# Start-up loads and tap set-up of phase 0, and the schedule of the first chunk's expert rows and of chunk 2's convolution in phase 1

A Trainium2 kernel in raw Bass, reviewed for correctness before it was run.

## The reference

~~~python
import jax, jax.numpy as jnp
from jax import lax
import numpy as np
D_MODEL = 1024
BATCH = 1
SEQ = 1024
DEPTH = 1
MIX_WIDTH = D_MODEL
ATTN_HEADS = 8
HEAD_DIM = 64
ATTN_WIDTH = ATTN_HEADS * HEAD_DIM
CONV_WIDTH = MIX_WIDTH - ATTN_WIDTH
CONV_KERNEL = 31
IN_COLS = 3 * ATTN_WIDTH + 2 * CONV_WIDTH
Q_BLOCK = 128
PEER_HEADS = 8
PEER_KEY_DIM = 128
PEER_HALF = PEER_KEY_DIM // 2
N_KEYS = 128
N_EXPERTS = N_KEYS * N_KEYS
PEER_TOPK = 16
PEER_CHUNK = 128
EPS = 1e-6
kernel_name = "hymba_sbattn_conformer_peer"
def rms_norm(x, g):
    xf = x.astype(jnp.float32)
    y = xf * lax.rsqrt(jnp.mean(xf * xf, axis=-1, keepdims=True) + EPS)
    return (y * g.astype(jnp.float32)).astype(x.dtype)
def layer_norm(x, g, b):
    xf = x.astype(jnp.float32)
    mu = jnp.mean(xf, axis=-1, keepdims=True)
    xc = xf - mu
    var = jnp.mean(xc * xc, axis=-1, keepdims=True)
    y = xc * lax.rsqrt(var + EPS) * g.astype(jnp.float32) + b.astype(jnp.float32)
    return y.astype(x.dtype)
def stick_breaking_attention(q, k, v):
    B, H, S, hd = q.shape
    qf, kf, vf = q.astype(jnp.float32), k.astype(jnp.float32), v.astype(jnp.float32)
    scale = hd ** -0.5
    key_pos = jnp.arange(S)
    n_blocks = S // Q_BLOCK
    def block(i):
        start = i * Q_BLOCK
        qb = lax.dynamic_slice_in_dim(qf, start, Q_BLOCK, axis=2)
        z = jnp.einsum('bhqd,bhkd->bhqk', qb, kf) * scale
        q_pos = start + jnp.arange(Q_BLOCK)
        mask = key_pos[None, :] < q_pos[:, None]
        log_keep = jnp.where(mask, jax.nn.log_sigmoid(-z), 0.0)
        later = lax.cumsum(log_keep, axis=3, reverse=True) - log_keep
        att = jnp.where(mask, jnp.exp(jax.nn.log_sigmoid(z) + later), 0.0)
        return jnp.einsum('bhqk,bhkd->bhqd', att, vf)
    out = lax.map(block, jnp.arange(n_blocks))
    out = out.transpose(1, 2, 0, 3, 4).reshape(B, H, S, hd)
    return out.astype(q.dtype)
def conformer_conv(u, conv_w, conv_b, ln_g, ln_b):
    a, gate = jnp.split(u, 2, axis=-1)
    h = a * jax.nn.sigmoid(gate)
    h = lax.conv_general_dilated(
        h, conv_w[:, None, :], window_strides=(1,),
        padding=[(CONV_KERNEL - 1, 0)],
        dimension_numbers=('NWC', 'WIO', 'NWC'),
        feature_group_count=CONV_WIDTH) + conv_b
    h = layer_norm(h, ln_g, ln_b)
    return jax.nn.silu(h)
def hybrid_mixer(x, norm_g, w_in, q_norm_g, k_norm_g, attn_out_g, conv_w, conv_b,
                 conv_ln_g, conv_ln_b, w_out):
    B, S, _ = x.shape
    xn = rms_norm(x, norm_g)
    proj = jnp.einsum('bsd,de->bse', xn, w_in)
    q, k, v, c = jnp.split(proj, [ATTN_WIDTH, 2 * ATTN_WIDTH, 3 * ATTN_WIDTH], axis=-1)
    q = rms_norm(q.reshape(B, S, ATTN_HEADS, HEAD_DIM), q_norm_g).transpose(0, 2, 1, 3)
    k = rms_norm(k.reshape(B, S, ATTN_HEADS, HEAD_DIM), k_norm_g).transpose(0, 2, 1, 3)
    v = v.reshape(B, S, ATTN_HEADS, HEAD_DIM).transpose(0, 2, 1, 3)
    o_attn = stick_breaking_attention(q, k, v).transpose(0, 2, 1, 3).reshape(B, S, ATTN_WIDTH)
    o_attn = rms_norm(o_attn, attn_out_g)
    o_conv = conformer_conv(c, conv_w, conv_b, conv_ln_g, conv_ln_b)
    mixed = jnp.concatenate([o_attn, o_conv], axis=-1)
    return x + jnp.einsum('bse,ed->bsd', mixed, w_out)
def peer_ffn(xn, wq, sub_k1, sub_k2, u_tab, v_tab):
    B, S, D = xn.shape
    xt = xn.reshape(-1, PEER_CHUNK, D)
    k1 = sub_k1.astype(jnp.float32)
    k2 = sub_k2.astype(jnp.float32)
    def chunk(xc):
        qh = jnp.einsum('cd,de->ce', xc, wq).reshape(-1, PEER_HEADS, PEER_KEY_DIM).astype(jnp.float32)
        s1 = jnp.einsum('chd,hnd->chn', qh[..., :PEER_HALF], k1)
        s2 = jnp.einsum('chd,hnd->chn', qh[..., PEER_HALF:], k2)
        v1, i1 = lax.top_k(s1, PEER_TOPK)
        v2, i2 = lax.top_k(s2, PEER_TOPK)
        cand = (v1[..., :, None] + v2[..., None, :]).reshape(-1, PEER_HEADS, PEER_TOPK * PEER_TOPK)
        cidx = (i1[..., :, None] * N_KEYS + i2[..., None, :]).reshape(-1, PEER_HEADS, PEER_TOPK * PEER_TOPK)
        top_s, pos = lax.top_k(cand, PEER_TOPK)
        experts = jnp.take_along_axis(cidx, pos, axis=-1)
        gates = jax.nn.softmax(top_s, axis=-1)
        u_sel = u_tab[experts]
        act = jax.nn.gelu(jnp.einsum('chkd,cd->chk', u_sel, xc).astype(jnp.float32), approximate=False)
        w = (gates * act).astype(xc.dtype)
        v_sel = v_tab[experts]
        return jnp.einsum('chk,chkd->cd', w, v_sel)
    y = lax.map(chunk, xt)
    return y.reshape(B, S, D)
def setup_inputs(seed: int = 0) -> dict:
    key = jax.random.key(seed)
    ks = jax.random.split(key, 16)
    f32 = jnp.float32
    n = lambda k, shape, s: (jax.random.normal(k, shape, f32) * s)
    gain = lambda k, shape: 1.0 + 0.01 * jax.random.normal(k, shape, f32)
    return {
        "x": jax.random.normal(ks[0], (BATCH, SEQ, D_MODEL), f32),
        "norm_mix_g": gain(ks[1], (DEPTH, D_MODEL)),
        "w_in": n(ks[2], (DEPTH, D_MODEL, IN_COLS), D_MODEL ** -0.5),
        "q_norm_g": gain(ks[3], (DEPTH, HEAD_DIM)),
        "k_norm_g": gain(ks[4], (DEPTH, HEAD_DIM)),
        "attn_out_g": gain(ks[5], (DEPTH, ATTN_WIDTH)),
        "conv_w": n(ks[6], (DEPTH, CONV_KERNEL, CONV_WIDTH), CONV_KERNEL ** -0.5),
        "conv_b": n(ks[7], (DEPTH, CONV_WIDTH), 0.01),
        "conv_ln_g": gain(ks[8], (DEPTH, CONV_WIDTH)),
        "conv_ln_b": n(ks[9], (DEPTH, CONV_WIDTH), 0.01),
        "w_out": n(ks[10], (DEPTH, MIX_WIDTH, D_MODEL), MIX_WIDTH ** -0.5),
        "norm_ffn_g": gain(ks[11], (DEPTH, D_MODEL)),
        "peer_wq": n(ks[12], (DEPTH, D_MODEL, PEER_HEADS * PEER_KEY_DIM), D_MODEL ** -0.5),
        "peer_k1": n(ks[13], (DEPTH, PEER_HEADS, N_KEYS, PEER_HALF), PEER_HALF ** -0.5),
        "peer_k2": n(ks[14], (DEPTH, PEER_HEADS, N_KEYS, PEER_HALF), PEER_HALF ** -0.5),
        "peer_u": n(jax.random.fold_in(ks[15], 0), (DEPTH, N_EXPERTS, D_MODEL), D_MODEL ** -0.5),
        "peer_v": n(jax.random.fold_in(ks[15], 1), (DEPTH, N_EXPERTS, D_MODEL), PEER_HEADS ** -0.5),
    }
def reference(x, norm_mix_g, w_in, q_norm_g, k_norm_g, attn_out_g, conv_w, conv_b,
              conv_ln_g, conv_ln_b, w_out, norm_ffn_g, peer_wq, peer_k1, peer_k2,
              peer_u, peer_v):
    h = x
    for l in range(DEPTH):
        h = hybrid_mixer(h, norm_mix_g[l], w_in[l], q_norm_g[l], k_norm_g[l], attn_out_g[l],
                         conv_w[l], conv_b[l], conv_ln_g[l], conv_ln_b[l], w_out[l])
        h = h + peer_ffn(rms_norm(h, norm_ffn_g[l]), peer_wq[l], peer_k1[l], peer_k2[l],
                         peer_u[l], peer_v[l])
    return h
_drawn_inputs = setup_inputs
def setup_inputs(seed=0):
    import zlib
    import numpy as np
    out = dict(_drawn_inputs(seed))
    spreads = {}
    factors = {'norm_mix_g': 3.718,
     'q_norm_g': 6.516,
     'k_norm_g': 7.229,
     'attn_out_g': 23.767,
     'conv_b': 13.901,
     'conv_ln_g': 33.823,
     'conv_ln_b': 34.447,
     'norm_ffn_g': 21.361}
    for name, (base, spread) in spreads.items():
        noise = np.random.default_rng([zlib.crc32(name.encode()), seed]).standard_normal(out[name].shape)
        drawn = base * np.exp(spread * noise) if base else spread * noise
        out[name] = __import__('jax').numpy.asarray(drawn.astype(out[name].dtype))
    for name, factor in factors.items():
        out[name] = (out[name] * factor).astype(out[name].dtype)
    return out
~~~

## The kernel before

This version passed the check below.

Parts that the change does not touch are left out, as marked.

~~~python
import numpy as np
import concourse.bass as bass
from concourse import mybir
F32 = mybir.dt.float32
BF16 = mybir.dt.bfloat16
I32 = mybir.dt.int32
U32 = mybir.dt.uint32
ALU = mybir.AluOpType
ACT = mybir.ActivationFunctionType
AXX = mybir.AxisListType.X
P = 128
SEQ, D = 1024, 1024
CHUNKS = SEQ // P
KT_D = D // P
HEADS, HD = 8, 64
AW = HEADS * HD
CW = D - AW
AB = AW // P
CB = CW // P
TAPS = 31
HALO = TAPS - 1
COLS = 3 * AW + 2 * CW
BANK = 512
PH, TOPK, NKEYS = 8, 16, 128
HALF = 64
ROWS = PH * TOPK
EPS = 1e-6
NEG = -1.0e30
LOWEST = -3.0e38
RING = {"u": 6, "v": 7}
EARLY = 6 * TOPK
AHEAD = EARLY // TOPK
EARLY_RING = 8
LAG = 20
SLOTS = ROWS
DIAGS = 8
SPREAD = TOPK + 1
ADD_H = (LAG + 4, LAG + 8)
FULL, STUB = 4, 4
WIDE = FULL * TOPK
CANDS = WIDE + (TOPK - FULL) * STUB
ATT0, ATT_STEP = 0, 5
ATT_SOFT, ATT_SUM, ATT_EXP = 2, 4, 5
ATT_T0, ATT_T1, ATT_USE = 6, 7, 8
ATT_END = ATT0 + ATT_STEP * (HEADS - 1) + ATT_USE
UNITS = 2 * HEADS
LEAD = 7
OWN_TAPS = 8
CONV_T, LN_STAT, LN_SCALE, CONV_BACK = (ATT_END + n for n in (-1, 0, 2, 3))
O_MEAN, O_NORM, O_T = (ATT_END + n for n in (1, 2, 3))
MIX, MIX_SLOTS = ATT_END + 6, 16
H_ADD, H_MEAN, H_NORM, H_T = (MIX + MIX_SLOTS + n for n in (0, 1, 3, 4))
QUERY, QUERY_SLOTS = H_T + 2, 18
QUERIED = (QUERY + QUERY_SLOTS // 2 + 1, QUERY + QUERY_SLOTS + 1)
SCORE = (QUERIED[0] + 1, QUERIED[0] + 2, QUERIED[1] + 1, QUERIED[1] + 2)
SEARCH = tuple(SCORE[1] + 1 + 2 * n for n in range(5)) + tuple(SCORE[3] + 1 + 2 * n for n in range(5))
CAND = SEARCH[-1] + 1
BEST = tuple(CAND + 3 + n for n in range(10))
SHIFT, SPLIT, LOOK = BEST[-1] + 1, BEST[-1] + 1, BEST[-1] + 2
LOOKS = 8
EXPERTS = LOOK + LOOKS
GATES = EXPERTS + 1
FRONT_SLOTS = GATES + 1
EARLY_TAPS = range(TAPS - OWN_TAPS)
TAP_SLOTS = ([ATT_END + 5 + n * (SEARCH[0] - ATT_END - 5) // len(EARLY_TAPS) for n in EARLY_TAPS]
             + [ATT0 + ATT_SUM + 2 + ATT_STEP * n for n in range(OWN_TAPS)])
SECOND_TAPS = [3 + 2 * n for n in EARLY_TAPS]
KEY_HALVES = 2 * PH
assert len(TAP_SLOTS) == TAPS and TAP_SLOTS[-1] < CONV_T and FRONT_SLOTS <= SLOTS
def spread(view, dims):
    return bass.AP(view.tensor, view.offset, [list(view.ap[0])] + [list(d) for d in dims])
def row_of(c, e):
    return ROWS * c + e
def hold(eng, sem, value, passed):
    eng.wait_ge(sem, value)
    eng.sem_inc(passed, 1)
def later(i):
# ... lines 78 to 92 left out
def build(nc, x, norm_mix_g, w_in, q_norm_g, k_norm_g, attn_out_g, conv_w, conv_b, conv_ln_g,
          conv_ln_b, w_out, norm_ffn_g, peer_wq, peer_k1, peer_k2, peer_u, peer_v, out):
    keep = Map(nc, nc.sbuf_base)
    ident = keep.tile("ident", [P, P], F32)
    ident_b = keep.tile("ident_b", [P, P], BF16)
    mask = keep.tile("mask", [P, P], BF16)
    kT = keep.tile("kT", [P, AB, SEQ], F32)
    vals = keep.tile("vals", [P, CHUNKS, AW], F32)
    keys_T = keep.tile("keys_T", [P, PH, NKEYS], F32)
    NVEC = KT_D + 4 * CB + 2
    vec = keep.tile("vec", [P, NVEC], F32)
    counting = keep.tile("counting", [P, TOPK, PH], BF16)
    taps = keep.tile("taps", [P, CB, TAPS], F32)
    w_kept = keep.tile("w_kept", [P, KT_D, D], F32)
    actT = keep.tile("actT", [P, KT_D, P], F32)
    qT = keep.tile("qT", [P, AB, P], F32)
    conv_in = keep.tile("conv_in", [P, CB, HALO + P], F32)
    acc = keep.tile("acc", [P, CB, P], F32)
    h_res = keep.tile("h_res", [P, D], F32)
    g_ffn = keep.tile("g_ffn", [P, D], F32)
    hn_next = keep.tile("hn_next", [P, D], F32)
    stat = keep.tile("stat", [P, 8], F32)
    gate_sum = keep.tile("gate_sum", [P, 2, PH], F32)
    experts = [keep.tile(f"experts{n}", [P, ROWS], I32) for n in range(2)]
    gates = [keep.tile(f"gates{n}", [P, ROWS], F32) for n in range(2)]
    dots = keep.tile("dots", [P, ROWS], F32)
    late = Map(nc, keep.at)
    wo_sb = late.tile("wo_sb", [P, KT_D, D], F32)
    wq_sb = late.tile("wq_sb", [P, KT_D, D], F32)
    log_keep = [late.tile(f"log_keep{n}", [P, SEQ], F32) for n in range(2)]
    relu_z = [late.tile(f"relu_z{n}", [P, SEQ], F32) for n in range(2)]
    top_v = late.tile("top_v", [P, PH, 2, TOPK], F32)
    top_i = late.tile("top_i", [P, PH, 2, TOPK], U32)
    best_v = late.tile("best_v", [P, PH, TOPK], F32)
    best_i = late.tile("best_i", [P, PH, TOPK], U32)
# ... lines 128 to 134 left out
    qT_spill = nc.dram_tensor("qT_spill", [CHUNKS, P, AW], F32, kind="Internal").ap()
    hT_spill = nc.dram_tensor("hT_spill", [P, CB, HALO + SEQ], F32, kind="Internal").ap()
    psum = nc.alloc_psum_tensor("psum", [P, 8, BANK], F32)
    S = Shared()
# ... lines 139 to 153 left out
    S.row_in = {kind: [nc.alloc_semaphore(f"{kind}_in{n}") for n in range(RING[kind])] for kind in "uv"}
    S.early_in = [nc.alloc_semaphore(f"early_in{n}") for n in range(EARLY_RING)]
    S.dotted = nc.alloc_semaphore("dotted")
    W = Scratch(log_keep[1][:, :].rearrange("p (h t) -> p h t", t=P), log_keep[0][:, 0:PH * CANDS],
                [r[:, :] for r in relu_z], top_v, top_i, best_v, best_i)
    S.q_in = nc.alloc_semaphore("q_in")
    S.c_in = nc.alloc_semaphore("c_in")
    S.wo_loaded = nc.alloc_semaphore("wo_loaded")
    S.tapped = nc.alloc_semaphore("tapped")
    S.conv_T = nc.alloc_semaphore("conv_T")
    S.bn_done = nc.alloc_semaphore("bn_done")
    S.ln_done = nc.alloc_semaphore("ln_done")
    S.ln_eps = nc.alloc_semaphore("ln_eps")
    S.ln_rooted = nc.alloc_semaphore("ln_rooted")
    S.ln_recip = nc.alloc_semaphore("ln_recip")
    S.cn_done = nc.alloc_semaphore("cn_done")
    S.cT_ready = nc.alloc_semaphore("cT_ready")
    S.swished = nc.alloc_semaphore("swished")
    S.z_ready = nc.alloc_semaphore("z_ready")
    S.abs_done = nc.alloc_semaphore("abs_done")
    S.exp_done = nc.alloc_semaphore("exp_done")
    S.ln_done1 = nc.alloc_semaphore("ln_done1")
    S.relu_done = nc.alloc_semaphore("relu_done")
    S.summed = nc.alloc_semaphore("summed")
    S.stick = nc.alloc_semaphore("stick")
    S.att_done = nc.alloc_semaphore("att_done")
    S.att_T = nc.alloc_semaphore("att_T")
    S.att_copied = nc.alloc_semaphore("att_copied")
    S.attended = nc.alloc_semaphore("attended")
    S.o_squared = nc.alloc_semaphore("o_squared")
    S.o_meaned = nc.alloc_semaphore("o_meaned")
    S.o_rooted = nc.alloc_semaphore("o_rooted")
    S.o_recip = nc.alloc_semaphore("o_recip")
    S.o_normed = nc.alloc_semaphore("o_normed")
    S.o_T = nc.alloc_semaphore("o_T")
    S.o_copied = nc.alloc_semaphore("o_copied")
    S.wq_loaded = nc.alloc_semaphore("wq_loaded")
    S.wq_first = nc.alloc_semaphore("wq_first")
    S.g_loaded = nc.alloc_semaphore("g_loaded")
    S.x_in = nc.alloc_semaphore("x_in")
    S.mixed = nc.alloc_semaphore("mixed")
    S.h_done = nc.alloc_semaphore("h_done")
    S.h_squared = nc.alloc_semaphore("h_squared")
    S.h_meaned = nc.alloc_semaphore("h_meaned")
    S.h_rooted = nc.alloc_semaphore("h_rooted")
    S.h_recip = nc.alloc_semaphore("h_recip")
    S.h_normed = nc.alloc_semaphore("h_normed")
    S.h_T = nc.alloc_semaphore("h_T")
    S.h_copied = nc.alloc_semaphore("h_copied")
    S.queried = nc.alloc_semaphore("queried")
    S.queries_copied = nc.alloc_semaphore("queries_copied")
    S.scored = nc.alloc_semaphore("scored")
    S.top8 = nc.alloc_semaphore("top8")
    S.index8 = nc.alloc_semaphore("index8")
    S.replaced = nc.alloc_semaphore("replaced")
    S.top16 = nc.alloc_semaphore("top16")
    S.index16 = nc.alloc_semaphore("index16")
    S.top_floated = nc.alloc_semaphore("top_floated")
    S.cand_done = nc.alloc_semaphore("cand_done")
    S.best8 = nc.alloc_semaphore("best8")
    S.bindex8 = nc.alloc_semaphore("bindex8")
    S.breplaced = nc.alloc_semaphore("breplaced")
    S.best16 = nc.alloc_semaphore("best16")
    S.bindex16 = nc.alloc_semaphore("bindex16")
    S.split = nc.alloc_semaphore("split")
    S.split_i = nc.alloc_semaphore("split_i")
    S.split_t = nc.alloc_semaphore("split_t")
    S.split_j = nc.alloc_semaphore("split_j")
    S.matched = nc.alloc_semaphore("matched")
    S.picked = nc.alloc_semaphore("picked")
    S.folded = nc.alloc_semaphore("folded")
    S.looked = nc.alloc_semaphore("looked")
    S.experts_done = nc.alloc_semaphore("experts_done")
    S.g_shifted = nc.alloc_semaphore("g_shifted")
    S.g_exped = nc.alloc_semaphore("g_exped")
    S.g_summed = nc.alloc_semaphore("g_summed")
    S.g_recip = nc.alloc_semaphore("g_recip")
    S.gates_done = nc.alloc_semaphore("gates_done")
    S.taken = nc.alloc_semaphore("taken")
    S.row_added = nc.alloc_semaphore("row_added")
    S.weighted = nc.alloc_semaphore("weighted")
    S.dve_passed = nc.alloc_semaphore("dve_passed")
# ... lines 236 to 243 left out
def phase0(block, nc, S, base, psum, ident, ident_b, mask, kT, vals, keys_T, w_kept, wo_sb, wq_sb, actT, qT,
# ... lines 245 to 248 left out
    GROUPS = COLS // BANK
    Q, K, V, A, G = range(GROUPS)
    ORDER = (A, G, Q, K, V)
    w_sb = m.tile("w_sb", [P, GROUPS, KT_D, BANK], F32)
    x_in = m.tile("x_in", [P, D], F32)
    xn = m.tile("xn", [P, D], F32)
    xnT = m.tile("xnT", [P, KT_D, P], F32)
    squares = m.tile("squares", [P, 2 * AW], F32)
    qn, kn = squares[:, 0:AW], squares[:, AW:]
    qT_out = m.tile("qT_out", [P, AW], F32)
    sig = m.tile("sig", [P, CW], F32)
    glu = m.tile("glu", [P, CW], F32)
    hT_out = m.tile("hT_out", [P, CB, P], F32)
    rows = m.tile("rows", [P, P], F32)
    taps_turn = Map(nc, m.at)
    taps_row = m.tile("taps_row", [TAPS, CW], F32)
    keys = S.g_ffn[:, :].rearrange("p (h a d) -> p h a d", h=PH, a=2)
    x_stat = m.tile("x_stat", [P, 4], F32)
    qk_stat = m.tile("qk_stat", [P, 4, 2 * HEADS], F32)
    soft = S.hn_next
    relu_attT = S.h_res
    bn = m.tile("first_bn", [P, 6], F32)
    ln_stat = m.tile("first_ln_stat", [P, 8], F32)
    spare = vals[:, CHUNKS - 2:, :].rearrange("p c n -> p (c n)")
    wide = m.tile("first_wide", [P, SEQ], F32)[:, :]
    W = Scratch(spare.rearrange("p (h t) -> p h t", t=P), spare[:, 0:PH * CANDS], [wide, wide],
                taps_turn.tile("first_top_v", [P, PH, 2, TOPK], F32), taps_turn.tile("first_top_i", [P, PH, 2, TOPK], U32),
                m.tile("first_best_v", [P, PH, TOPK], F32), m.tile("first_best_i", [P, PH, TOPK], U32))
    assert m.at <= nc.sbuf_usable_end
    NVEC = vec.shape[1]
    ps = [psum[:, b, :] for b in (0, 1, 4, 4, 1)]
    z_ps = psum[:, 2:4, :].rearrange("p b n -> p (b n)")
    X, Y = psum[:, 2, :], psum[:, 3, :]
    tA, tB, tC = psum[:, 5, :], psum[:, 6, :], psum[:, 7, :]
    sem = nc.alloc_semaphore
    small_in, w_loaded = sem("small_in"), [sem(f"w_loaded{g}") for g in range(GROUPS)]
    x_loaded, consts, zeroed, setup_T, setup_copied = (
        sem("x_loaded"), sem("consts"), sem("zeroed"), sem("setup_T"), sem("setup_copied"))
    x_squared, x_meaned, x_rooted, x_recip, x_normed = (
        sem("x_squared"), sem("x_meaned"), sem("x_rooted"), sem("x_recip"), sem("x_normed"))
    xT_ready, xT_copied = sem("xT_ready"), sem("xT_copied")
    projected = [sem(f"projected{g}") for g in range(GROUPS)]
    qk_squared, qk_summed, qk_meaned, qk_rooted, qk_recip, q_normed, k_normed = (
        sem("qk_squared"), sem("qk_summed"), sem("qk_meaned"), sem("qk_rooted"), sem("qk_recip"),
        sem("q_normed"), sem("k_normed"))
    qT_ready, kT_ready, hT_ready = sem("qT_ready"), sem("kT_ready"), sem("hT_ready")
    qT_copied, kT_copied, hT_copied, v_copied = (
        sem("qT_copied"), sem("kT_copied"), sem("hT_copied"), sem("v_copied"))
    gated, glu_done = sem("gated"), sem("glu_done")
    qT_stored, hT_stored, h_kept = sem("qT_stored"), sem("hT_stored"), sem("h_kept")
    S.kT_copied, S.qT_stored, S.hT_stored = kT_copied, qT_stored, hT_stored
    w_second = sem("w_second")
    keys_in, keys_turned, keys_copied = sem("keys_in"), sem("keys_turned"), sem("keys_copied")
    NSMALL = 8
    LAST = CHUNKS - 1
    o_norm, cn = soft[:, 0:AW], soft[:, AW:]
    hn = z_ps
# ... lines 306 to 308 left out
    @block.sync
    def _(sp):
        sp.dma_start(x_in[:, :], x[0, 0:P, :]).then_inc(x_loaded, 16)
        r = 0
        for v, n in ((norm_mix_g, KT_D), (attn_out_g, AB), (conv_b, CB), (conv_ln_g, CB),
                     (conv_ln_b, CB)):
            sp.dma_start(rows[r:r + n, :], v[0, :].rearrange("(n p) -> n p", p=P)).then_inc(small_in, 16)
            r += n
        for v in (q_norm_g, k_norm_g):
            sp.dma_start(rows[r:r + 1, :].rearrange("o (two d) -> o two d", two=2),
                         v[0:1, :].unsqueeze(1).to_broadcast([1, 2, HD])).then_inc(small_in, 16)
            r += 1
        sp.dma_start(taps_row[:, :], conv_w[0, :, :]).then_inc(small_in, 16)
        def load_w(g):
            parts = 2 if g == ORDER[0] else 1
            for n in range(parts):
# ... lines 325 to 328 left out
        def next_x(i):
            sp.wait_ge(x_normed, i + 1)
            sp.dma_start(x_in[:, :], x[0, bass.ds((i + 1) * P, P), :]).then_inc(x_loaded, 16)
        def store_q(i):
# ... lines 333 to 335 left out
        def store_h(i):
            sp.wait_ge(hT_copied, i + 1)
            sp.dma_start(hT_spill[:, :, bass.ds(i * P + HALO, P)], hT_out[:, :, :]).then_inc(hT_stored, 16)
        for g in (A, G, Q):
            load_w(g)
        next_x(0)
        for g in (K, V):
            load_w(g)
        for n, k in enumerate((peer_k1, peer_k2)):
            sp.dma_start(keys[:, :, n, :], k[0].rearrange("h n d -> n h d")).then_inc(keys_in, 16)
        store_h(0)
# ... lines 347 to 351 left out
        sp.wait_ge(keys_turned, 1)
        sp.dma_start(S.g_ffn[:, :], norm_ffn_g[0:1, :].to_broadcast([P, D])).then_inc(S.g_loaded, 16)
        sp.wait_ge(S.attended, HEADS)
        sp.dma_start(S.h_res[:, :], x[0, 0:P, :]).then_inc(S.x_in, 16)
        sp.wait_ge(S.tapped, TAPS * CB)
        sp.wait_ge(hT_stored, 32)
        sp.dma_start(conv_in[:, :, :], hT_spill[:, :, P:2 * P + HALO]).then_inc(S.c_in, 16)
# ... lines 359 to 361 left out
        sp.wait_ge(S.mixed, 1)
        for n, landed in enumerate((S.wq_first, S.wq_loaded)):
            at = slice(n * BANK, (n + 1) * BANK)
            sp.dma_start(w_kept[:, :, at], peer_wq[0, :, at].rearrange("(k p) n -> p k n", p=P)).then_inc(landed, 16)
        for i in range(2, CHUNKS):
            store_h(i)
            if i == LAST - 2:
                sp.wait_ge(S.tapped, 2 * TAPS * CB)
                sp.wait_ge(hT_stored, 48)
                sp.dma_start(conv_in[:, :, :], hT_spill[:, :, 2 * P:3 * P + HALO]).then_inc(S.c_in, 16)
# ... lines 372 to 382 left out
    def _(pool):
        nc.gpsimd.memset(ident[:, :], 0.0).then_inc(zeroed, 1)
        nc.gpsimd.memset(mask[:, :], 0.0).then_inc(zeroed, 1)
        pool.wait_ge(zeroed, 2)
        nc.gpsimd.affine_select(out=ident[:, :], in_=ident[:, :], compare_op=ALU.not_equal, fill=1.0,
                                base=0, pattern=[[-1, P]], channel_multiplier=1).then_inc(consts, 1)
        nc.gpsimd.affine_select(out=mask[:, :], in_=mask[:, :], compare_op=ALU.is_gt, fill=NEG,
                                base=0, pattern=[[-1, P]], channel_multiplier=1).then_inc(consts, 1)
        nc.gpsimd.iota(counting[:, :, :], pattern=[[1, TOPK], [0, PH]], base=0, channel_multiplier=0,
                       allow_small_or_imprecise_dtypes=True).then_inc(consts, 1)
        pool.wait_ge(consts, 3)
        nc.gpsimd.tensor_copy(ident_b[:, :], ident[:, :]).then_inc(consts, 1)
        nc.gpsimd.memset(kT[:, :, :], 0.0).then_inc(zeroed, 1)
        nc.gpsimd.memset(vals[:, :, :], 0.0).then_inc(zeroed, 1)
        nc.gpsimd.memset(conv_in[:, :, 0:HALO], 0.0).then_inc(zeroed, 1)
        pool.wait_ge(S.experts_done, 1)
        for e in range(EARLY):
            if e >= EARLY_RING:
                pool.wait_ge(S.dotted, e - EARLY_RING + 1)
            nc.gpsimd.indirect_dma_start(
                w_kept[:, e % EARLY_RING, :], None, peer_u[0],
                bass.IndirectOffsetOnAxis(S.experts[0][:, e:e + 1], 0)).then_inc(S.early_in[e % EARLY_RING], 16)
    @block.tensor
    def _(pe):
        pe.wait_ge(consts, 4)
        pe.wait_ge(small_in, 16 * NSMALL)
        nc.tensor.transpose(tC[:, 0:NVEC], rows[0:NVEC, :], ident[0:NVEC, 0:NVEC])
        for c in range(CB):
            last = nc.tensor.transpose(tC[:, P + c * 32:P + c * 32 + TAPS],
                                       taps_row[:, c * P:(c + 1) * P], ident[0:TAPS, 0:TAPS])
        last.then_inc(setup_T, 1)
        def transpose_keys():
            pe.wait_ge(keys_in, 32)
            for h in range(PH):
                last = nc.tensor.transpose((X, Y)[h // 4][:, (h % 4) * P:(h % 4 + 1) * P],
                                           keys[:, h, :, :].rearrange("p a d -> p (a d)"), ident[:, :])
            last.then_inc(keys_turned, 1)
        def transpose_x(i):
            pe.wait_ge(x_normed, i + 1)
            if i:
                pe.wait_ge(xT_copied, KT_D * i)
            for k in range(KT_D):
                last = nc.tensor.transpose((tA, tB)[k // 4][:, (k % 4) * P:(k % 4 + 1) * P],
                                           xn[:, k * P:(k + 1) * P], ident[:, :])
                if k % 4 == 3:
                    last.then_inc(xT_ready, 1)
        def project(i, g, half=None):
            if i == 0 and half != 1:
                pe.wait_ge(w_loaded[g], 16)
            if half != 1:
                if g == V:
                    pe.wait_ge(glu_done, i + 1)
                elif g == K:
                    pe.wait_ge(gated, i + 1)
                elif i:
# ... lines 438 to 457 left out
        def transpose_glu(i):
            pe.wait_ge(setup_copied, 2)
            if not isinstance(i, int) or i:
                pe.wait_ge(hT_copied, i)
# ... lines 462 to 487 left out
        def first_transpose_conv():
            pe.wait_ge(S.tapped, TAPS * CB)
            pe.wait_ge(keys_copied, 2)
            for c in range(CB):
# ... lines 492 to 504 left out
        def second_transpose_conv():
            pe.wait_ge(S.tapped, 2 * TAPS * CB)
            pe.wait_ge(xT_copied, KT_D * CHUNKS)
            for c in range(CB):
# ... lines 509 to 515 left out
        mix, transpose_h, query, score_keys = tensor_front(nc, pe, S, W, (z_ps, z_ps), w_kept, w_kept)
        def chunk(i, after_g=None, after_q=None, after_k=None, inside_v=None):
            project(i, A)
            project(i, G)
# ... lines 520 to 532 left out
            project(i, V, 0)
            if inside_v:
                inside_v()
            if i > 1:
                transpose_glu(i)
# ... lines 538 to 550 left out
            score_keys(0, 2)
            score_keys(0, 3)
        transpose_x(0)
        chunk(0, inside_v=lambda: transpose_qk(0))
        first_scores()
        chunk(1, after_g=first_transpose_weights, after_q=attend_first, after_k=turn_back,
              inside_v=first_transpose_conv_back)
        transpose_qk(1)
        for n in range(MIX_SLOTS):
# ... lines 560 to 575 left out
        for i in range(3, LAST):
            chunk(i)
            transpose_qk(i)
        chunk(LAST, after_g=second_transpose_conv, after_k=second_transpose_conv_back)
        transpose_qk(LAST)
    @block.scalar
    def _(act):
# ... lines 583 to 591 left out
                act.wait_ge(x_recip, i)
            nc.scalar.activation(x_stat[:, 2:3], x_stat[:, 1:2], ACT.Sqrt).then_inc(x_rooted, 1)
        def copy_xT(i):
            act.wait_ge(setup_copied, 2)
            if i:
                act.wait_ge(projected[V], i)
            for k in range(KT_D):
# ... lines 599 to 663 left out
        def first_rms():
            act.wait_ge(S.attended, HEADS)
            act.wait_ge(S.att_T, 2 * HEADS)
            nc.scalar.activation(o_norm, tC, ACT.Square, accum_out=S.stat[:, 0:1]).then_inc(S.o_squared, 1)
            act.wait_ge(S.o_meaned, 1)
            nc.scalar.activation(S.stat[:, 2:3], S.stat[:, 1:2], ACT.Sqrt).then_inc(S.o_rooted, 1)
# ... lines 670 to 691 left out
        square_h, root_h, copy_h, copy_queries, exp_gates = scalar_front(nc, act, S, W, (z_ps, z_ps))
        def chunk(i):
            if 3 <= i < LAST:
                square_x(i + 1)
# ... lines 696 to 713 left out
                copy_xT(i + 1)
            if i:
                copy_qk(i)
        nc.scalar.preload_act_table(ACT.Sqrt)
        square_x(0)
        root_x(0)
        copy_xT(0)
        chunk(0)
        first_soften()
        square_x(2)
# ... lines 724 to 750 left out
    def _(dve):
        def norm_x(i):
# ... lines 753 to 757 left out
            if not isinstance(i, int) or i:
                dve.wait_ge(x_normed, i)
            nc.vector.reciprocal(x_stat[:, 3:4], x_stat[:, 2:3]).then_inc(x_recip, 1)
            dve.wait_ge(x_recip, i + 1)
            nc.vector.tensor_scalar(xn[:, :], x_in[:, :], x_stat[:, 3:4], None, ALU.mult).then_inc(x_normed, 1)
        def norm_qk(i):
            dve.wait_ge(qk_squared, 2 * (i + 1))
# ... lines 765 to 803 left out
        def first_norm_o():
# ... lines 805 to 808 left out
            dve.wait_ge(S.o_recip, 1)
            nc.vector.tensor_scalar(o_norm, tC, S.stat[:, 3:4], None, ALU.mult).then_inc(S.o_normed, 1)
        def first_convolve(f, t):
            if t == 0:
# ... lines 813 to 817 left out
            else:
                dve.wait_ge(S.tapped, (TAPS * f + t) * CB)
            for c in range(CB):
                if t == 0:
# ... lines 822 to 871 left out
        norm_x(0)
        dve.wait_ge(setup_T, 1)
        nc.vector.tensor_copy(vec[:, :], tC[:, 0:NVEC]).then_inc(setup_copied, 1)
        nc.vector.tensor_copy(taps[:, :, :], tC[:, P:P + CB * 32].rearrange("p (c t) -> p c t", t=32)[:, :, 0:TAPS]).then_inc(setup_copied, 1)
        glu_(0)
        norm_x(1)
        convolve_first(0, 0, 7)
# ... lines 879 to 887 left out
        dve.wait_ge(keys_turned, 1)
        for t, bank in enumerate((X, Y)):
            nc.vector.tensor_copy(keys_T[:, 4 * t:4 * t + 4, :],
                                  bank.rearrange("p (h n) -> p h n", n=NKEYS)).then_inc(keys_copied, 1)
        convolve_first(0, 27, TAPS)
        first_ln()
        norm_qk(1)
# ... lines 895 to 941 left out
def tensor_front(nc, pe, S, W, z, wo_sb, wq_sb):
    def mix(f, n):
        if n == 0:
            pe.wait_ge(S.stick, UNITS * (f + 1))
            pe.wait_ge(S.o_copied, AB * (f + 1))
            pe.wait_ge(S.swished, CB * (f + 1))
            pe.wait_ge(S.wo_loaded, 32 if later(f) else 16)
# ... lines 949 to 1023 left out
def vector_front(nc, dve, S, W, z, rows_through):
# ... lines 1025 to 1082 left out
    BY_RANK = [[PH, TOPK], [1, PH]]
    OF_HEADS = [[1, TOPK], [TOPK, PH]]
    def add_candidates(f, n):
# ... lines 1086 to 1092 left out
        nc.vector.tensor_tensor(
            spread(cand[:, 0, at:], [[CANDS, PH], [cols, rows], [1, cols]]),
            spread(W.top_v[:, 0, 0, first:], [[2 * TOPK, PH], [1, rows], [0, cols]]),
            spread(W.top_v[:, 0, 1, :], [[2 * TOPK, PH], [0, rows], [1, cols]]), ALU.add).then_inc(S.cand_done, 1)
    def search_candidates(f, n):
        stage, part = n // 2, n % 2
# ... lines 1099 to 1144 left out
    EVERY_SOURCE = [[ROWS, TOPK], [PH, TOPK], [1, PH]]
    OF_SOURCE = [[PH, TOPK], [0, TOPK], [1, PH]]
# ... lines 1147 to 1202 left out
def phase1(block, nc, S, W, base, psum, ident, ident_b, mask, kT, vals, keys_T, w_kept, wo_sb, wq_sb, actT, qT,
# ... lines 1204 to 1206 left out
    ring_v = m.tile("ring_v", [P, RING["v"] - 1, D], F32)
    slots = {"u": [w_kept[:, n, :] for n in range(RING["u"])],
             "v": [ring_v[:, n, :] for n in (0, 1, 2, 4, 5)] + [w_kept[:, KT_D - 1, :], ring_v[:, 3, :]]}
    diag = m.tile("diag", [P, DIAGS, P], F32)
    small = Map(nc, m.at)
    bn = small.tile("bn", [P, 6], F32)
    ln_stat = small.tile("ln_stat", [P, 8], F32)
    dots = S.dots
    geld = small.tile("geld", [P, ROWS], F32)
    weights = small.tile("weights", [P, ROWS], F32)
# ... lines 1217 to 1225 left out
    w_ps = psum[:, 6:8, :].rearrange("p b n -> p (b n)")
    sem = nc.alloc_semaphore
    y_stored = sem("y_stored")
    TAP_OPS = TAPS * CB
    row_in, dotted = S.row_in, S.dotted
    gelued, diagonal, h_added, y_copied, half_added = (
        sem("gelued"), sem("diagonal"), sem("h_added"), sem("y_copied"), sem("half_added"))
    weighted, row_added = S.weighted, S.row_added
    pool_passed = sem("pool_passed")
    side_added = sem("side_added")
    FIRST, TAIL = 0, CHUNKS - 1
    MIXED = (30, 70)
    CAUGHT = ROWS - LAG
    first_at = {4 + e * (SLOTS - 5) // CAUGHT: e for e in range(CAUGHT)}
    SIDE = ([row_of(FIRST, e) for e in range(CAUGHT) if (e % 3 != 0 if MIXED[0] <= e < MIXED[1] else e % 4 == 3)]
            + [row_of(TAIL, e) for e in range(ROWS - LAG, ROWS) if e % 3 == 0])
    FIRST_SIDES = len([n for n in SIDE if n < ROWS])
    y_side = w_kept[:, KT_D - 2, :]
    in_side = lambda c, e: row_of(c, e) in SIDE
    def pe_rows(n):
        return n + 1 - len([t for t in SIDE if t <= n])
    def slot(kind, n):
        return slots[kind][n % RING[kind]]
    def landed(kind, n):
        earlier = EARLY if kind == "u" else 0
        return row_in[kind][n % RING[kind]], 16 * ((n - earlier) // RING[kind] + 1)
    def slot_before(kind, n):
        before = n - RING[kind]
        if kind == "u" and before < EARLY:
            return max(e for e in range(EARLY) if e % EARLY_RING == n % RING["u"])
        return before
    def u_at(c, s):
        if c != FIRST:
            return s
        e = EARLY + s // 2
        return e if s % 2 == 0 and e < ROWS else None
    def v_at(c, s):
        if c == FIRST:
            return (FIRST, first_at[s]) if s in first_at else None
        return (c, s - LAG) if s >= LAG else (c - 1, s - LAG + ROWS)
    def diagonal_at(c, s):
        if c == FIRST and s < SLOTS - LAG + SPREAD:
            return (FIRST, first_at[s + LAG - SPREAD]) if s + LAG - SPREAD in first_at else None
        return (c, s - SPREAD) if s >= SPREAD else (c - 1, s - SPREAD + ROWS)
    def heads_ended(c, s):
        if c == FIRST:
            h = AHEAD + s // (2 * TOPK) - 1
            return [h] if s and s % (2 * TOPK) == 0 and h < PH - 1 else []
        return [s // TOPK - 1] if s and s % TOPK == 0 else []
    def units_of(f):
        keys = (f + 1) * P
# ... lines 1277 to 1290 left out
    def _(sp):
# ... lines 1292 to 1305 left out
        def step(c, f):
            if f is not None:
                load_front(f)
            if c is not None and later(c):
                store(c - 1)
        over_chunks(step)
# ... lines 1312 to 1314 left out
    def _(pool):
        def step(c, f):
            if c is None:
                return
            hold(pool, S.experts_done, c + 1, pool_passed)
            for s in range(SLOTS):
                u, v = u_at(c, s), v_at(c, s)
                if u is not None:
                    gather("u", c, u)
                if v is not None:
                    gather("v", *v)
        def gather(kind, c, e):
            n = row_of(c, e)
            before = slot_before(kind, n)
            if before >= 0 and kind == "u":
                hold(pool, dotted, before + 1, pool_passed)
            elif n == 0:
                hold(pool, S.kT_copied, CHUNKS, pool_passed)
            elif n == 3:
                hold(pool, S.hT_stored, 16 * CHUNKS, pool_passed)
            elif n == RING["v"] - 2:
                hold(pool, dotted, EARLY, pool_passed)
            elif n == RING["v"] - 1:
                hold(pool, S.qT_stored, 16 * CHUNKS, pool_passed)
            elif before >= 0 and before in SIDE:
                hold(pool, side_added, SIDE.index(before) + 1, pool_passed)
            elif before >= 0:
                hold(pool, row_added, pe_rows(before), pool_passed)
            nc.gpsimd.indirect_dma_start(
                slot(kind, n), None, peer_u[0] if kind == "u" else peer_v[0],
# ... lines 1345 to 1351 left out
    def _(pe):
# ... lines 1353 to 1373 left out
        def transpose_weights(f, a, u):
# ... lines 1375 to 1378 left out
            else:
                pe.wait_ge(S.o_copied, AB * f)
                if f == 1:
                    pe.wait_ge(S.swished, 2 * CB)
# ... lines 1383 to 1628 left out
    def _(dve):
# ... lines 1630 to 1649 left out
        def norm_o(f):
# ... lines 1651 to 1655 left out
            nc.vector.tensor_scalar(o_norm, o_ps, S.stat[:, 3:4], None, ALU.mult).then_inc(S.o_normed, 1)
        def convolve(f, t):
            if t == 0:
                dve.wait_ge(S.c_in, 16 * f)
# ... lines 1660 to 1694 left out
        def hn_go_live(c):
# ... lines 1696 to 1698 left out
            nc.vector.tensor_copy(hn, S.hn_next[:, :]).then_inc(S.taken, 1)
        def dot_row(c, e):
            if e == 0:
                dve.wait_ge(S.taken, c + 1)
# ... lines 1703 to 1707 left out
            nc.vector.tensor_tensor_reduce(out=row, in0=row, in1=hn,
                                           scale=1.0, scalar=0.0, op0=ALU.mult, op1=ALU.add,
                                           accum_out=dots[:, e:e + 1]).then_inc(dotted, 1)
        def weigh_rows(c, h):
            dve.wait_ge(gelued, PH * c + h + 1)
            if h == 0:
                dve.wait_ge(S.gates_done, c + 1)
            if later(c):
                dve.wait_ge(diagonal, pe_rows(row_of(c - 1, (h + 1) * TOPK) - 1))
            at = slice(h * TOPK, (h + 1) * TOPK)
            nc.vector.tensor_tensor(weights[:, at], geld[:, at], S.gates[c % 2][:, at], ALU.mult).then_inc(weighted, 1)
# ... lines 1719 to 1729 left out
        def end_first_y():
            dve.wait_ge(S.taken, FIRST + 2)
            dve.wait_ge(side_added, FIRST_SIDES)
            for j in range(2):
                at = slice(j * BANK, (j + 1) * BANK)
                if j == 0:
                    dve.wait_ge(half_added, FIRST + 1)
                else:
                    dve.wait_ge(row_added, pe_rows(ROWS - 1))
                nc.vector.tensor_tensor(y_out[:, at], y_ps[:, at], y_side[:, at], ALU.add).then_inc(y_copied, 1)
        def end_y():
            dve.wait_ge(row_added, pe_rows(CHUNKS * ROWS - 1))
            dve.wait_ge(side_added, len(SIDE))
            dve.wait_ge(y_stored, 16 * (CHUNKS - 1))
            nc.vector.tensor_tensor(y_out[:, :], y_ps, y_side, ALU.add).then_inc(y_copied, 2)
        def front(f, s):
            a, after = divmod(s - ATT0 - ATT_SUM, ATT_STEP)
            if 0 <= a < HEADS and after < 2:
                if f < 4 and after == 0:
                    accumulate(f, a, 1)
                elif f >= 4:
                    accumulate(f, a, after)
            if f > 1:
                for t in range(TAPS - OWN_TAPS, TAPS):
                    if s == TAP_SLOTS[t]:
                        convolve(f, t)
            if f < CHUNKS - 1:
                for t in EARLY_TAPS:
                    if s == (TAP_SLOTS if f > 1 else SECOND_TAPS)[t]:
                        convolve(f + 1, t)
            if s == O_MEAN:
                mean_o(f)
# ... lines 1762 to 1791 left out
        def front_slot(f, s):
            if f is None:
                return
            if s + LEAD < SLOTS:
                if later(f):
                    front(f, s + LEAD)
            elif f + 1 < CHUNKS:
                front(f + 1, s + LEAD - SLOTS)
        def step(c, f):
            if c is not None and later(c):
                hn_go_live(c)
            for s in range(SLOTS):
                if c is not None:
                    u, v = u_at(c, s), v_at(c, s)
                    if u is not None:
                        dot_row(c, u)
                    if s == 1 and later(c):
                        weigh_rows(c - 1, PH - 1)
                    if s:
                        for h in heads_ended(c, s - 1):
                            weigh_rows(c, h)
                    if c == FIRST and v is not None and in_side(*v):
                        add_row_aside(SIDE.index(row_of(*v)))
                    if c == FIRST + 1 and s == LAG:
                        end_first_y()
                front_slot(f, s)
        for h in range(AHEAD):
            weigh_rows(FIRST, h)
        over_chunks(step)
        weigh_rows(CHUNKS - 1, PH - 1)
        for n in range(FIRST_SIDES, len(SIDE)):
            add_row_aside(n)
        end_y()
_INS = ["x", "norm_mix_g", "w_in", "q_norm_g", "k_norm_g", "attn_out_g", "conv_w", "conv_b", "conv_ln_g",
        "conv_ln_b", "w_out", "norm_ffn_g", "peer_wq", "peer_k1", "peer_k2", "peer_u", "peer_v"]
def kernel(**inputs):
    import concourse.bacc as _bacc
# ... lines 1829 to 1831 left out
    for name in _INS:
        a = np.ascontiguousarray(inputs[name])
        arrays[f"in_{name}"] = a
        args.append(nc.dram_tensor(f"in_{name}", a.shape, mybir.dt.from_np(a.dtype), kind="ExternalInput").ap())
    args.append(nc.dram_tensor("out_0", [1, SEQ, D], F32, kind="ExternalOutput").ap())
# ... lines 1837 to 1840 left out
~~~

## The change

The change shortens the start of the kernel. The small vectors are loaded from two queues, the convolution taps arrive and are transposed only after the first two projections, and the large GpSimd memsets wait until the first normalisation is over.
In phase 1 the first eight expert rows left over from the early set are gathered at once and dotted while VectorE would otherwise wait on the first attention head of chunk 1. The remaining 24 rows are spread three slots apart.
All of chunk 2's taps move into its own front, and the share of first-chunk rows that VectorE adds aside is retuned.

~~~diff
--- before.py
+++ after.py
@@ -63,9 +63,9 @@
 FRONT_SLOTS = GATES + 1
 EARLY_TAPS = range(TAPS - OWN_TAPS)
 TAP_SLOTS = ([ATT_END + 5 + n * (SEARCH[0] - ATT_END - 5) // len(EARLY_TAPS) for n in EARLY_TAPS]
              + [ATT0 + ATT_SUM + 2 + ATT_STEP * n for n in range(OWN_TAPS)])
-SECOND_TAPS = [3 + 2 * n for n in EARLY_TAPS]
+SECOND_TAPS = [ATT0 + 1 + n * (ATT_END - 4) // TAPS for n in range(TAPS)]
 KEY_HALVES = 2 * PH
 assert len(TAP_SLOTS) == TAPS and TAP_SLOTS[-1] < CONV_T and FRONT_SLOTS <= SLOTS
 def spread(view, dims):
     return bass.AP(view.tensor, view.offset, [list(view.ap[0])] + [list(d) for d in dims])
@@ -298,9 +298,12 @@
     qT_stored, hT_stored, h_kept = sem("qT_stored"), sem("hT_stored"), sem("h_kept")
     S.kT_copied, S.qT_stored, S.hT_stored = kT_copied, qT_stored, hT_stored
     w_second = sem("w_second")
     keys_in, keys_turned, keys_copied = sem("keys_in"), sem("keys_turned"), sem("keys_copied")
-    NSMALL = 8
+    taps_in = sem("taps_in")
+    VECTORS = ((0, norm_mix_g, KT_D), (KT_D, attn_out_g, AB), (KT_D + AB, conv_b, CB),
+               (KT_D + AB + CB, conv_ln_g, CB), (KT_D + AB + 2 * CB, conv_ln_b, CB))
+    NSMALL = 7
     LAST = CHUNKS - 1
     o_norm, cn = soft[:, 0:AW], soft[:, AW:]
     hn = z_ps
     def block_of(a):
@@ -308,18 +311,10 @@
         return slice(n * P, (n + 1) * P)
     @block.sync
     def _(sp):
         sp.dma_start(x_in[:, :], x[0, 0:P, :]).then_inc(x_loaded, 16)
-        r = 0
-        for v, n in ((norm_mix_g, KT_D), (attn_out_g, AB), (conv_b, CB), (conv_ln_g, CB),
-                     (conv_ln_b, CB)):
+        for r, v, n in VECTORS[:4]:
             sp.dma_start(rows[r:r + n, :], v[0, :].rearrange("(n p) -> n p", p=P)).then_inc(small_in, 16)
-            r += n
-        for v in (q_norm_g, k_norm_g):
-            sp.dma_start(rows[r:r + 1, :].rearrange("o (two d) -> o two d", two=2),
-                         v[0:1, :].unsqueeze(1).to_broadcast([1, 2, HD])).then_inc(small_in, 16)
-            r += 1
-        sp.dma_start(taps_row[:, :], conv_w[0, :, :]).then_inc(small_in, 16)
         def load_w(g):
             parts = 2 if g == ORDER[0] else 1
             for n in range(parts):
                 k, rows_in = KT_D // parts, D // parts
@@ -335,10 +330,12 @@
                          qT_out[:, :]).then_inc(qT_stored, 16)
         def store_h(i):
             sp.wait_ge(hT_copied, i + 1)
             sp.dma_start(hT_spill[:, :, bass.ds(i * P + HALO, P)], hT_out[:, :, :]).then_inc(hT_stored, 16)
-        for g in (A, G, Q):
-            load_w(g)
+        load_w(A)
+        load_w(G)
+        sp.dma_start(taps_row[:, :], conv_w[0, :, :]).then_inc(taps_in, 16)
+        load_w(Q)
         next_x(0)
         for g in (K, V):
             load_w(g)
         for n, k in enumerate((peer_k1, peer_k2)):
@@ -391,8 +388,9 @@
         nc.gpsimd.iota(counting[:, :, :], pattern=[[1, TOPK], [0, PH]], base=0, channel_multiplier=0,
                        allow_small_or_imprecise_dtypes=True).then_inc(consts, 1)
         pool.wait_ge(consts, 3)
         nc.gpsimd.tensor_copy(ident_b[:, :], ident[:, :]).then_inc(consts, 1)
+        pool.wait_ge(x_normed, 1)
         nc.gpsimd.memset(kT[:, :, :], 0.0).then_inc(zeroed, 1)
         nc.gpsimd.memset(vals[:, :, :], 0.0).then_inc(zeroed, 1)
         nc.gpsimd.memset(conv_in[:, :, 0:HALO], 0.0).then_inc(zeroed, 1)
         pool.wait_ge(S.experts_done, 1)
@@ -405,13 +403,15 @@
     @block.tensor
     def _(pe):
         pe.wait_ge(consts, 4)
         pe.wait_ge(small_in, 16 * NSMALL)
-        nc.tensor.transpose(tC[:, 0:NVEC], rows[0:NVEC, :], ident[0:NVEC, 0:NVEC])
-        for c in range(CB):
-            last = nc.tensor.transpose(tC[:, P + c * 32:P + c * 32 + TAPS],
-                                       taps_row[:, c * P:(c + 1) * P], ident[0:TAPS, 0:TAPS])
-        last.then_inc(setup_T, 1)
+        nc.tensor.transpose(tC[:, 0:NVEC], rows[0:NVEC, :], ident[0:NVEC, 0:NVEC]).then_inc(setup_T, 1)
+        def transpose_taps():
+            pe.wait_ge(taps_in, 16)
+            for c in range(CB):
+                last = nc.tensor.transpose(tC[:, P + c * 32:P + c * 32 + TAPS],
+                                           taps_row[:, c * P:(c + 1) * P], ident[0:TAPS, 0:TAPS])
+            last.then_inc(setup_T, 1)
         def transpose_keys():
             pe.wait_ge(keys_in, 32)
             for h in range(PH):
                 last = nc.tensor.transpose((X, Y)[h // 4][:, (h % 4) * P:(h % 4 + 1) * P],
@@ -550,9 +550,9 @@
         def score_first():
             score_keys(0, 2)
             score_keys(0, 3)
         transpose_x(0)
-        chunk(0, inside_v=lambda: transpose_qk(0))
+        chunk(0, after_g=transpose_taps, inside_v=lambda: transpose_qk(0))
         first_scores()
         chunk(1, after_g=first_transpose_weights, after_q=attend_first, after_k=turn_back,
               inside_v=first_transpose_conv_back)
         transpose_qk(1)
@@ -591,9 +591,9 @@
             if not isinstance(i, int) or i:
                 act.wait_ge(x_recip, i)
             nc.scalar.activation(x_stat[:, 2:3], x_stat[:, 1:2], ACT.Sqrt).then_inc(x_rooted, 1)
         def copy_xT(i):
-            act.wait_ge(setup_copied, 2)
+            act.wait_ge(setup_copied, 1)
             if i:
                 act.wait_ge(projected[V], i)
             for k in range(KT_D):
                 if k % 4 == 0:
@@ -713,8 +713,13 @@
             if i < LAST:
                 copy_xT(i + 1)
             if i:
                 copy_qk(i)
+        for r, v in ((NVEC - 2, q_norm_g), (NVEC - 1, k_norm_g)):
+            act.dma_start(rows[r:r + 1, :].rearrange("o (two d) -> o two d", two=2),
+                          v[0:1, :].unsqueeze(1).to_broadcast([1, 2, HD])).then_inc(small_in, 16)
+        for r, v, n in VECTORS[4:]:
+            act.dma_start(rows[r:r + n, :], v[0, :].rearrange("(n p) -> n p", p=P)).then_inc(small_in, 16)
         nc.scalar.preload_act_table(ACT.Sqrt)
         square_x(0)
         root_x(0)
         copy_xT(0)
@@ -871,8 +876,9 @@
                                                accum_out=S.dots[:, e:e + 1]).then_inc(S.dotted, 1)
         norm_x(0)
         dve.wait_ge(setup_T, 1)
         nc.vector.tensor_copy(vec[:, :], tC[:, 0:NVEC]).then_inc(setup_copied, 1)
+        dve.wait_ge(setup_T, 2)
         nc.vector.tensor_copy(taps[:, :, :], tC[:, P:P + CB * 32].rearrange("p (c t) -> p c t", t=32)[:, :, 0:TAPS]).then_inc(setup_copied, 1)
         glu_(0)
         norm_x(1)
         convolve_first(0, 0, 7)
@@ -1233,12 +1239,17 @@
     weighted, row_added = S.weighted, S.row_added
     pool_passed = sem("pool_passed")
     side_added = sem("side_added")
     FIRST, TAIL = 0, CHUNKS - 1
-    MIXED = (30, 70)
+    AT_ONCE = 8
     CAUGHT = ROWS - LAG
+    kept = range(EARLY + AT_ONCE, ROWS)
+    apart = len(kept) - 0
+    u_slot = {e: 3 * n if n < apart else 42 + 4 * (n - apart) for n, e in enumerate(kept)}
+    first_u = {at: e for e, at in u_slot.items()}
+    head_ends = {u_slot[(h + 1) * TOPK - 1] + 1: h for h in range(AHEAD, PH - 1)}
     first_at = {4 + e * (SLOTS - 5) // CAUGHT: e for e in range(CAUGHT)}
-    SIDE = ([row_of(FIRST, e) for e in range(CAUGHT) if (e % 3 != 0 if MIXED[0] <= e < MIXED[1] else e % 4 == 3)]
+    SIDE = ([row_of(FIRST, e) for e in range(CAUGHT) if (e % 4 != 0 if 30 <= e < 70 else e % 3 == 2)]
             + [row_of(TAIL, e) for e in range(ROWS - LAG, ROWS) if e % 3 == 0])
     FIRST_SIDES = len([n for n in SIDE if n < ROWS])
     y_side = w_kept[:, KT_D - 2, :]
     in_side = lambda c, e: row_of(c, e) in SIDE
@@ -1256,10 +1267,9 @@
         return before
     def u_at(c, s):
         if c != FIRST:
             return s
-        e = EARLY + s // 2
-        return e if s % 2 == 0 and e < ROWS else None
+        return first_u.get(s)
     def v_at(c, s):
         if c == FIRST:
             return (FIRST, first_at[s]) if s in first_at else None
         return (c, s - LAG) if s >= LAG else (c - 1, s - LAG + ROWS)
@@ -1268,10 +1278,9 @@
             return (FIRST, first_at[s + LAG - SPREAD]) if s + LAG - SPREAD in first_at else None
         return (c, s - SPREAD) if s >= SPREAD else (c - 1, s - SPREAD + ROWS)
     def heads_ended(c, s):
         if c == FIRST:
-            h = AHEAD + s // (2 * TOPK) - 1
-            return [h] if s and s % (2 * TOPK) == 0 and h < PH - 1 else []
+            return [head_ends[s]] if s in head_ends else []
         return [s // TOPK - 1] if s and s % TOPK == 0 else []
     def units_of(f):
         keys = (f + 1) * P
         return ((0, BANK, keys), (1, 0, BANK)) if keys > BANK else ((1, 0, keys),)
@@ -1316,8 +1325,11 @@
         def step(c, f):
             if c is None:
                 return
             hold(pool, S.experts_done, c + 1, pool_passed)
+            if c == FIRST:
+                for e in range(EARLY, EARLY + AT_ONCE):
+                    gather("u", FIRST, e)
             for s in range(SLOTS):
                 u, v = u_at(c, s), v_at(c, s)
                 if u is not None:
                     gather("u", c, u)
@@ -1749,14 +1761,14 @@
                     accumulate(f, a, 1)
                 elif f >= 4:
                     accumulate(f, a, after)
             if f > 1:
-                for t in range(TAPS - OWN_TAPS, TAPS):
+                for t in range(TAPS - OWN_TAPS, TAPS) if f > 2 else range(TAPS):
+                    if s == (TAP_SLOTS if f > 2 else SECOND_TAPS)[t]:
+                        convolve(f, t)
+            if 1 < f < CHUNKS - 1:
+                for t in EARLY_TAPS:
                     if s == TAP_SLOTS[t]:
-                        convolve(f, t)
-            if f < CHUNKS - 1:
-                for t in EARLY_TAPS:
-                    if s == (TAP_SLOTS if f > 1 else SECOND_TAPS)[t]:
                         convolve(f + 1, t)
             if s == O_MEAN:
                 mean_o(f)
             if s == O_NORM:
@@ -1813,11 +1825,16 @@
                     if c == FIRST and v is not None and in_side(*v):
                         add_row_aside(SIDE.index(row_of(*v)))
                     if c == FIRST + 1 and s == LAG:
                         end_first_y()
+                elif s + LEAD >= SLOTS:
+                    dot_row(FIRST, EARLY + s + LEAD - SLOTS)
                 front_slot(f, s)
-        for h in range(AHEAD):
-            weigh_rows(FIRST, h)
+                if c is None and s == SLOTS - 1:
+                    for h in range(AHEAD):
+                        weigh_rows(FIRST, h)
+                    for e in range(EARLY + LEAD, EARLY + AT_ONCE):
+                        dot_row(FIRST, e)
         over_chunks(step)
         weigh_rows(CHUNKS - 1, PH - 1)
         for n in range(FIRST_SIDES, len(SIDE)):
             add_row_aside(n)
~~~

## The check

The check is the build for the chip, then a run in the instruction-level simulator with its race detector on. The run must end, and the outputs must be finite and agree with the reference within bounds. The ways it can end:

A. it passes
B. a data race: two accesses to the same memory (SBUF, PSUM or DRAM) that nothing orders, a PSUM bank conflict among them
C. a semaphore race: a wait that different increments can meet, or an increment or clear that is not ordered with a wait and can change what the wait sees
D. deadlock or hang: instructions wait on each other for ever, whether the build finds the cycle, the simulator stops, or the run times out
E. NaN or inf turns up in an output or on the way
F. wrong values: finite, but they differ from the reference by more than the check allows
G. a read of memory that was never written or still holds another tile's data, or an access out of bounds
H. the build refuses the kernel: no space, an operand or instruction that the hardware rules do not allow, or a check of the builder such as low-precision accumulation
I. the chip stops the program with an error

## The review, before the run

**Small loads.** `VECTORS[:4]` gives four DMAs on SP. ACT issues two gains and `VECTORS[4:]`, three more. That is 7 × 16 = 112, and `NSMALL = 7` waits for exactly 112, so only all seven together can meet the wait although two queues feed `small_in`. Rows 0–7, 8–11, 12–15, 16–19, 20–23, 24 and 25 fill all `NVEC` = 26 rows. The ACT DMAs precede every ACT wait.

**Bank 7 (`tC`).** The Trainium skill's "PSUM — Partial Sum Buffer" page makes one bank shared by two engines an error even at disjoint columns. The vec copy and the later tap transposes therefore need an order.
- `transpose_taps` runs after projections A and G, which need `xT_copied`.
- ACT's `copy_xT(0)` waits `setup_copied` 1, which is the vec copy.
- The taps copy waits `setup_T` 2.
- The next visible writer, `transpose_glu`, waits `setup_copied` 2.

**Weaker wait in `copy_xT`.** ACT needs only `vec`, the first increment. `taps` is read by the convolution, whose input comes through `transpose_glu`, so the wait for 2 is still in that chain.

**DVE stall on `setup_T` 2.** PE reaches the taps after A and G, which need neither `glu_(0)` nor `norm_x(1)`. K needs `gated` and V needs `glu_done`; both come later. No cycle, provided `after_g` is called directly after G, as its name says.

**Pool memsets.** `pool.wait_ge(x_normed, 1)` depends on SP, ACT and DVE only. `consts` 4 is already out. The readers' waits on `zeroed` keep their counts.

**First-chunk rows.**
- `kept` is 104..127 and `u_slot` is 0, 3, …, 69.
- The `None` step dots 96..102 at slots 121..127, then 103 after the weighing. Step 0 starts at 104, so `dotted` rises in row order.
- Gathers 96..101 wait for `dotted` 89..94 through `slot_before`. Gathers 102 and 103 wait for 97 and 98, which DVE reaches at slots 121 and 122. Row 104 waits for 99.
- Each ring semaphore has one DMA outstanding. `landed` gives 16 for row 98 and 32 for row 104.

**Head 6.** Row 111 sits at slot 21, so `head_ends` is {22: 6} and `weigh_rows` runs at slot 23. Head 7 keeps its place in chunk 1.

**Weighing moved behind `front(1, 0..6)`.** This deserves the least trust. `front(1, 4)` runs `accumulate(1, 0, 1)`, which needs PE's scores and ACT's softening. If ACT stood at a diagonal waiting for `weighted` first, the engines would lock.
- The first diagonal is at slot 1 of step 0, since `first_at` starts at 4 and the offset is 3.
- ACT's softening is front slot 2, which falls in the `None` step if ACT shares `LEAD`.
- ACT must lead. Without it, in later chunks the gelu at slot 16 would wait for a dot behind an accumulate that needs ACT's slot 17, and the old version would have hung.
- PE's scores for head 0 need no weights.

**Side rows.** `SIDE` now has 53 first-chunk entries instead of 43. `pe_rows`, `SIDE.index` and `FIRST_SIDES` all derive from it. Rows 0 and 127 stay on PE. The first side row is 2, and Pool has already waited past `dotted` 97 before gathering it, so `y_side` (`w_kept` slot 6, early row 94) is free.

**Chunk 2's taps.** `SECOND_TAPS` is 1 + 39n//31, distinct, 1..38, below `CONV_T` = 42. Front 2 runs all 31 in order, then chunk 3's early 23 at 48..82. `S.tapped` therefore rises 248 → 372 in order, before chunk 3's reload of `conv_in`. Chunk 2's `conv_in` is loaded in phase 0 (`c_in` 32). Front 1 convolves nothing, and fronts 3..7 are unchanged.

**Lost transitive order.** DVE no longer waits `c_in` 32 during front 1. Apart from the dots of rows 96..100, its phase 1 writes still follow `gelued` or ACT's attention results, and ACT has finished phase 0 by then.

**Numerics and space.** Only the summation order moves. One semaphore is added and no tile.

Chances: A 81%, B 6%, C 3%, D 5%, E 1%, F 2%, G 1%, H 1%, I 0%.
Forecast: A

## The result

The version passed the check. It also gave the right result on a Trainium2 chip.

## Which parts matter

Each of these was run through the same check:

- the change without its part at lines 312 to 395 (from `r = 0`) of the kernel before: failed with a data race ("RaceCondition: Single-core race (core 0) / WRITE(rows_93) without proper synchronization with prior op WRITE(rows_93) that updates small_in to 80, but this WRITE only waited on small_in >= 0. Both are SDMA packets (numbered per (queue, engine) ring, over the whole run, in the order their producers registered them): prior is packets on HWDGE queue of Activation (qActDynamicHW) engines 0,1,2,3 (#2 on engine 0); current is packets on HWDGE queue of SP (qSPDynamicHW) engines 0,1,2,3 (#5 on engine 0): different DMA queues, and nothing but a waited semaphore o")
- the change without its part at lines 409 to 595 (from `nc.tensor.transpose(tC[:, 0:NVEC], rows[0:NVEC, :], ident[0:NVEC, 0:NV`) of the kernel before: failed with a data race ("RaceCondition: Single-core race (core 0) / READ(taps_row_94) without proper synchronization with prior op WRITE(taps_row_94) that updates taps_in to 16, but this READ only waited on taps_in >= 0. The prior op is SDMA packets on HWDGE queue of SP (qSPDynamicHW) engines 0 (#8 on engine 0). / Prior Instruction I-114 :  SP DMACopy out=[dt.float32@taps_row_94_set:[[512, 31], [1, 512]]] in=[dt.float32@in_conv_w_set:[[512, 31], [1, 512]]] queue=qSPDynamicHW mode=Copy oob_is_err=True cce_op=AluOpType.bypass single_packet=False ant_dge_precooked=True  update:S[ta")
- the change without its part at lines 717 to 875 (from `nc.scalar.preload_act_table(ACT.Sqrt)`) of the kernel before: deadlocked ("DeadlockException: Deadlock detected! / simulate(): machine quiescent with 25 timeline(s) still parked — deadlock: /   core 0 I-123: parked on SemWait { wait: SyncWait { sync_type: semaphore, id: 234, ant_name: Some("hT_copied"), wait_mode: sem_ge_imm, wait_value: Some(1), wait_reg: None }, receive_overhead_ns: 0 }")

## Why

The whole change passed, so the question is which orders carry it. Three runs with a part left out decide the start of phase 0. For phase 1 there is only the pass itself.

**`rows` on two queues.** SP writes rows 0–19 from `VECTORS[:4]`. ACT writes rows 24 and 25 and, from `VECTORS[4:]`, rows 20–23. Nothing orders the queues, so only disjoint rows keep them apart. With the old SP loads kept beside the new ACT loads, the check reported a write of `rows` against another write of `rows`. The packets named are on engines 0–3 of each queue, ACT's #2 and SP's #5. Counted from zero, both are the load of `conv_ln_b`.

**The count on `small_in`.** Four DMAs on SP and three on ACT give 7 × 16 = 112, which is what `pe.wait_ge(small_in, 16 * NSMALL)` asks. Each DMA adds at most 16, so a partial landing cannot reach it.

The run without the ACT loads shows the other side. The total stops at 4 × 16 = 64. PE's wait stands before all its transposes, so no hT transpose is issued and `hT_copied` stays 0. The printed waiter on `hT_copied` ≥ 1 agrees with `store_h(0)`, which comes after SP's vector loads. That waiter is downstream; by the count, PE is the one that holds it up. PE's own parked line is not printed.

**The taps.** They now land on their own `taps_in`, and `transpose_taps` waits for 16. With the old PE code back, the transposes waited on `consts` and `small_in` but not on `taps_in`, and the check reported a read of `taps_row` that had waited on `taps_in >= 0`.

**Bank 7.** `copy_xT` now waits for `setup_copied` 1, the vec copy. The tap transposes come after projections A and G, which use ACT's copies, so they follow VectorE's read of the bank. `dve.wait_ge(setup_T, 2)` puts the taps copy after them. That wait was left out only together with the ACT loads, in the run that deadlocked, so its own effect was not seen; without it VectorE could read `tC` before the tap transposes had finished.

**`taps_row` shares its bytes.** `taps_turn = Map(nc, m.at)` starts where `taps_row` starts. `first_top_v` and `first_top_i` take 1024 bytes each per partition, exactly the 2048 of `taps_row`. The load and the PE read are now later, so the margin is smaller. The search needs the key scores that `score_keys` makes on PE; where `score_first` is called lies in left-out lines. If VectorE writes these tiles, as `vector_front` suggests, it has also passed `setup_T` 2 first.

**First-chunk rows.** Rows 96–102 are dotted at slots 121–127 of the `None` step, and row 103 by `range(EARLY + LEAD, EARLY + AT_ONCE)`. Step 0 goes on at 104. Gathers 102 and 103 wait for `dotted` 97 and 98, reached at slots 121 and 122. Without the line for row 103, that row's dot would be missing and every later `dotted` count one short. This was not run.

**Weighing after `front(1, 0..6)`.** As the names read, `accumulate(1, 0, 1)` at front slot 4 needs ACT's softening, so ACT must soften the first head of chunk 1 before it waits for `weighted`. The body of `accumulate` and ACT's phase 1 code are left out. The completed run shows that these engines do not lock.

**Not settled.** The new `SECOND_TAPS`, the 53 side rows, the eight gathers at once and `pool.wait_ge(x_normed, 1)` were never taken out alone. The first run dropped that Pool wait together with the loads, so it says nothing about it.

## On a chip

The result says that this version also gave the right result on a Trainium2 chip, so that run leaves nothing open about its own values. By the Trainium skill's "PSUM — Partial Sum Buffer" page, two engines in one bank and quadrant collide only when their accesses meet in time, so one good run does not prove the order at bank 7; that rests on the waits in the code. Whether the new schedule is faster is shown by nothing above.

## The review in hindsight

The forecast was right. For phase 0 the deciding steps were the count "7 × 16 = 112", the check that the seven loads "fill all `NVEC` = 26 rows", and the chain through bank 7. The left-out runs bear on the first two: duplicated loads raced on `rows`, and with the ACT loads missing the run deadlocked, by the count at PE's wait.

For phase 1 the review rightly gave the moved weighing the least trust. It closed that place by arguing that ACT must lead, since "the old version would have hung" otherwise. This uses the known pass of the earlier version as evidence for lines that are left out, and the completed run agrees with it.

There is one real gap. The review says nothing of `taps_turn`, which lays `first_top_v` and `first_top_i` over `taps_row`. Moving the load and read of `taps_row` later makes that reuse a place to check. The visible lines go most of the way to close it: `dve.wait_ge(setup_T, 2)` stands early in VectorE's stream, ahead of any search that VectorE runs; the search code itself is left out.

## What to carry to other kernels

When loads are split over two queues, check that the destinations are disjoint and that the full sum of increments equals the wait: here duplicated loads raced and a run with three loads missing deadlocked. A load moved onto its own semaphore needs its reader to be still ordered after it, as the run with the old tap transposes shows. In a deadlock report, look behind the printed waiter for the count that can never be reached.
